# A change to a kernel

A Trainium2 kernel in raw Bass. Each change is traced through the code before it is run; then its result is given, and at the end why.

## The inputs

From the reference program:

~~~python
D_MODEL = 1024
BATCH = 1
SEQ = 1024
DEPTH = 1
DEC_BATCH = 8
DEC_SEQ = 4
PAST_LEN = 4096
PAGE_SIZE = 128
C_CONV = D_MODEL
CONV_WIDTH = 31
N_HEADS = 8
QK_NOPE = 128
QK_ROPE = 64
V_DIM = 128
Q_LORA = 384
KV_LORA = 256
ROPE_THETA = 10000.0
Q_BLOCK = 128
ATTN_SCALE = (QK_NOPE + QK_ROPE) ** -0.5
D_FF = 2816
FFN_CONV_WIDTH = 3
DN_ALPHA = (2.0 * DEPTH) ** 0.25
DN_BETA = (8.0 * DEPTH) ** -0.25
LN_EPS = 1e-5
RMS_EPS = 1e-6
SPLIT_Q = 2 * C_CONV
SPLIT_KV = SPLIT_Q + Q_LORA
SPLIT_KR = SPLIT_KV + KV_LORA
SPLIT_GATE = SPLIT_KR + QK_ROPE
IN_WIDTH = SPLIT_GATE + 2 * D_MODEL
POOL_NUM, POOL_DEN = 5, 4
kernel_name = 'hybrid_conformer_mla_convffn_deepnorm_step'
~~~

The reference program's inputs, by name, type and shape:

~~~text
x_prompt: float32 [1, 1024, 1024]
x_sample: float32 [8, 4, 1024]
cache_kv_latent: float32 [1, 320, 128, 256]
cache_k_rope: float32 [1, 320, 128, 64]
state_conv: float32 [1, 8, 30, 1024]
state_ffn_conv: float32 [1, 8, 2, 5632]
page_table: int32 [8, 32]
w_in: float32 [1, 1024, 4800]
b_in: float32 [1, 4800]
conv_dw_w: float32 [1, 31, 1024]
conv_dw_b: float32 [1, 1024]
conv_ln_g: float32 [1, 1024]
conv_ln_b: float32 [1, 1024]
w_conv_out: float32 [1, 1024, 1024]
q_norm_g: float32 [1, 384]
w_uq: float32 [1, 384, 1536]
kv_norm_g: float32 [1, 256]
w_uk: float32 [1, 256, 8, 128]
w_uv: float32 [1, 256, 8, 128]
w_mla_out: float32 [1, 1024, 1024]
w_mix_out: float32 [1, 1024, 1024]
ln1_g: float32 [1, 1024]
ln1_b: float32 [1, 1024]
w_up: float32 [1, 1024, 5632]
ffn_dw_w: float32 [1, 3, 5632]
ffn_dw_b: float32 [1, 5632]
w_down: float32 [1, 2816, 1024]
ln2_g: float32 [1, 1024]
ln2_b: float32 [1, 1024]
~~~

## The kernel

This version passes the check below. Parts that the changes do not touch are left out, as marked.

~~~python
from contextlib import ExitStack
import numpy as np
import concourse.bass as bass
from concourse import mybir
F32 = mybir.dt.float32
F32R = mybir.dt.float32r
BF16 = mybir.dt.bfloat16
I32 = mybir.dt.int32
ALU = mybir.AluOpType
ACT = mybir.ActivationFunctionType
AX = mybir.AxisListType
P = 128
D = 1024
S = 1024
NB, NT = 8, 4
NS = NB * NT
T = S + NS
CW = 31
FW = 3
H = 8
DN, DR, DV = 128, 64, 128
QL, KL = 384, 256
# ... lines 23 to 30 left out
C_KR = C_KV + KL
C_G = C_KR + DR
NEG = -1.0e30
MT = D // P
CH = T // 3
# ... lines 36 to 39 left out
V_A, V_GL, V_Q, V_KV, V_KR = 0, 8, 16, 19, 21
V_GA, V_GB, V_CB, V_LG, V_LB, V_QG, V_KG, V_FB = 22, 30, 38, 46, 54, 62, 65, 67
# ... lines 42 to 44 left out
def program(nc, A, O):
    ctx = ExitStack()
    with ctx:
        base0 = (nc.sbuf_base + 63) // 64 * 64
        top = nc.sbuf_usable_end
        def at(name, shape, dt, off):
            size = int(np.prod(shape[1:])) * (2 if dt == BF16 else 4)
            assert base0 + off + size <= top, (name, base0 + off + size, top)
            return nc.alloc_sbuf_tensor_at(name, shape, dt, offset=base0 + off)
        def sem(name):
            return ctx.enter_context(nc.semaphore(name))
        ident = at("ident", [P, P], F32, 0)
# ... lines 57 to 64 left out
        RAW, HL = 2, 4
        R0 = 4480
        wraw = at("wraw", [P, RAW, D], F32, R0)
        whi = at("whi", [P, HL, D], F32R, R0 + 8192)
        wlo = at("wlo", [P, HL, D], F32R, R0 + 24576)
# ... lines 70 to 72 left out
        N2 = N1C + MT
# ... lines 74 to 76 left out
        XB = MT * T * 4
# ... lines 78 to 92 left out
        Z = R1 + 4 * XB
# ... lines 94 to 109 left out
        psx = [ctx.enter_context(nc.psum_tensor(f"ps{n}", [P, 3, 512], F32)) for n in "ab"]
        pst = ctx.enter_context(nc.psum_tensor("pst", [P, 2, 512], F32))
# ... lines 112 to 123 left out
        zbuf = at("zbuf", [P, 6, T], F32, X0)
# ... lines 125 to 133 left out
        qnh = at("qnh", [P, 3, T], F32R, Z)
        rq = at("rq", [P, T], F32, Z + 12672)
        qrt2 = at("qrt2", [P, T], F32, X0 + 54912)
        U0 = X0 + 2 * XB
        orow = [at(f"orow{j}", [P, KL + DR], F32, (Z + 25344, Z + 29888)[j]) for j in range(2)]
# ... lines 139 to 142 left out
        qrf = at("qrf", [P, T], F32, X0 + 63360)
        vt = at("vt", [P, H, T], F32, U0)
        pth = at("pth", [P, 8, 2 * P], F32R, U0 + 33792)
# ... lines 146 to 153 stand in the diff
        cnr = at("cnr", [NS, KL], F32, Z + 27136)
        mnew = at("mnew", [H * NT, NB, NS], F32, Z + 28160)
        cnT = at("cnT", [P, 2, NS], F32, Z + 29184)
        krT = at("krT", [P, NS], F32, Z + 29440)
        idx = at("idx", [P, NB, 4], I32, Z + 29568)
        ptb = at("ptb", [P, NB], I32, Z + 29728)
        part = at("part", [P, 4], F32, Z + 29760)
        nmx = at("nmx", [P, 8], F32, Z + 29792)
        rs = at("rs", [P, 8], F32, Z + 29824)
        rr = at("rr", [P, 8], F32, Z + 29856)
        HT = H * NT
        NTL = PAST // P
        cb = [at(f"cb{j}", [P, NTL, KL], F32, X0 + j * 32768) for j in range(2)]
# ... lines 167 to 189 left out
        lfb = at("lfb", [NB, HT], F32, A0 + 52544)
        rfb = at("rfb", [NB, HT], F32, A0 + 52672)
        ffb = at("ffb", [NB, 4, HT], F32, A0 + 52800)
# ... lines 193 to 198 stand in the diff
        ol = at("ol", [P, 2, H, NS], F32, X0 + 65536)
        wuvp = at("wuvp", [P, 2, H * DV], F32, A0 + 16384)
        vth = at("vth", [P, MT, T], F32R, X0)
        vtl = at("vtl", [P, MT, T], F32R, X0 + XB)
        mgh = at("mgh", [P, MT, T], F32R, U0)
# ... lines 204 to 207 left out
        pfx = at("pfx", [P, 2 * FT, NB, FW - 1], F32, Z + 25344)
        x1h = at("x1h", [P, MT, T], F32R, X0 + XB)
        x1l = at("x1l", [P, MT, T], F32R, U0)
# ... lines 211 to 237 left out
        raw_in = [sem(f"w_raw_in{j}") for j in range(RAW)]
        kr_in = sem("w_kr_in")
        hi_done = sem("w_hi_done")
        lo_done = sem("w_lo_done")
        w_used = sem("w_used")
        free = [sem(f"acc_read_{n}") for n in "ab"]
# ... lines 244 to 265 left out
        orow_t = sem("latent_rows_transposed")
        orow_r = sem("latent_rows_read")
        orow_out = [sem(f"latent_rows_out{j}") for j in range(2)]
        hq_in = sem("head_weights_in")
        proj_done = sem("q_projected")
        proj_hi = sem("head_hi_done")
# ... lines 272 to 274 left out
        mx_done = sem("row_max_done")
# ... lines 276 to 281 left out
        o_read = sem("pv_read")
        va_done = sem("first_values_in_psum")
        v_lo = sem("value_lo_done")
        smp_in = sem("sample_tables_in")
# ... lines 286 to 369 left out
        U2 = list(uses)
# ... lines 371 to 400 left out
        def slot3(t, n):
            return t[:, n % t.shape[1], :].rearrange("p (k c) -> p k c", c=P)
# ... lines 403 to 405 left out
        PVB = (0, 1, 1, 0)
        kr_parts = ((0, 64, 0), (64, 32, 32), (96, 32, 0))
# ... lines 408 to 432 left out
        def y_half(t, n, h):
            b = YB[t]
            if b == "A":
# ... lines 436 to 442 left out
            return psx[i % 2][:, i // 2 % 2, 0:CH]
        TURN = [g + (g >= 4) for g in range(8)]
# ... lines 445 to 450 stand in the diff
            def load(n, src):
                sp.wait_ge(lo_done, n + 1)
                sp.dma_start(slot3(wraw, n % RAW), src).then_inc(raw_in[n % RAW], 16)
            for t in range(9):
                if t == 3:
                    load(0, w_in_v[:, :, 0:P])
                if t == 6:
                    load(1, w_in_v[:, :, D:D + P])
                if t >= 4:
                    sp.wait_ge(x_hi, t - 3)
                if t < 8:
                    sp.dma_start(xrow[t % 4][:, :], A["x_prompt"][0, t * P:(t + 1) * P, :]).then_inc(x_in[t % 4], 16)
                else:
                    sp.dma_start(xrow[0][0:NS, :], A["x_sample"].rearrange("b t c -> (b t) c")).then_inc(x_in[0], 16)
                if t == 0:
                    sp.dma_start(ident[:, :], A["c_ident"]).then_inc(c_in, 16)
            row = lambda v: v.rearrange("l (r p) -> (l r) p", p=P)
            rows = [(0, row(A["b_in"][:, 0:C_KR])), (V_GA, row(A["b_in"][:, C_G:])),
# ... lines 469 to 506 left out
            sp.wait_ge(w_used, N1C + HL)
# ... lines 508 to 510 left out
            sp.dma_start(zbuf[:, 0:5, :], z_d[0:5].rearrange("k p n -> p k n")).then_inc(z_in, 16)
            sp.wait_ge(stg_out[1], 16 * (MT + 4))
            sp.dma_start(gab[1][:, :], ga_d[1]).then_inc(ga_in[1], 16)
            sp.dma_start(zbuf[:, 5, :], z_d[5]).then_inc(z_in, 16)
            sp.dma_start(cs[:, :], A["c_rope"]).then_inc(cs_in, 16)
            with sp.Fori(1, MT // 2) as i:
                for t in range(2):
                    sp.wait_ge(lo_done, 2 * i + (N1C + t + 1))
                    sp.dma_start(slot3(wraw, (N1C + t) % RAW), w_co_v[:, :, bass.ds(i * (2 * P) + t * P, P)]
                                 ).then_inc(raw_in[(N1C + t) % RAW], 16)
            uq = A["w_uq"][0].rearrange("(k p) c -> p k c", p=P)
# ... lines 522 to 536 stand in the diff
            wv = lambda name: A[name].rearrange("l (k p) c -> p (l k) c", p=P)
            w_mla_v, w_up_v = wv("w_mla_out"), wv("w_up")
            w_mix_v = wm_d.rearrange("(k p) c -> p k c", p=P)
            w_dn_v = A["w_down"].rearrange("l (k p) c -> p (l k) c", p=P)
            def w_next(n):
                if n < N4:
                    load(n, w_mla_v[:, :, (n - N3) * P:(n - N3 + 1) * P])
                elif n < N5:
# ... lines 545 to 580 left out
            def ffn_load(g, kind):
                n, ns = blk(g, kind)
                sp.wait_ge(lo_done, n + 1)
                if kind in (DOWN0, DOWN1):
                    cols = slice(0, D // 2) if kind == DOWN0 else slice(D // 2, D)
# ... lines 586 to 588 left out
                else:
                    t = kind in (GATE1, VAL1)
                    c = (P if t else 0) + (F if kind in (VAL0, VAL1) else 0)
                    cols = slice(c, c + P) if g == "first" else bass.ds(g[0] * (4 * P) + (c + 2 * P * (1 + g[1])), P)
# ... lines 593 to 622 left out
        def _(act):
# ... lines 624 to 662 left out
            for m in range(MT):
                s = m % 2
                past = lambda t: 1 if m >= CSUM and t % 2 == 0 else 0
                for t in range(4):
# ... lines 667 to 671 left out
                    if t == 0:
# ... lines 673 to 681 left out
                        nc.scalar.activation(split(g_ext[s][:, HALO:]), acc(0), ACT.Identity,
                                             bias=vec[:, m + V_A:m + V_A + 1]).then_inc(free[0], 1)
# ... lines 684 to 687 left out
                    elif t == 1:
                        nc.scalar.activation(split(sg[s][:, :]), acc(1), ACT.Sigmoid,
                                             bias=vec[:, m + V_GL:m + V_GL + 1]).then_inc(free[1], 1)
# ... lines 691 to 731 left out
            def spread(c):
                act.wait_ge(cl_p, CP[f"b{c}"] + 1)
                part = slice(c * CH, (c + 1) * CH)
                nc.scalar.activation(stat[:, part], pst[:, 0, 0:CH], ACT.Copy)
                step(f"br{c}", nc.scalar.activation(s1[:, part], pst[:, 1, 0:CH], ACT.Copy))
            def swish(m):
# ... lines 738 to 740 left out
                step(f"x{m}", nc.scalar.activation(tmp[m % 2][:, :], u[:, m, :], ACT.Silu, scale=vec[:, V_LG + m:V_LG + m + 1],
                                                   bias=vec[:, V_LB + m:V_LB + m + 1]))
# ... lines 743 to 754 left out
            for m in range(MT):
# ... lines 756 to 758 left out
                if m == 5:
# ... lines 760 to 765 left out
                    act.dma_start(O["conv_p"][0, 0], krow[0:HALO, :]).then_inc(krow_out, 16)
                    for b in range(NB):
                        act.dma_start(O["conv_s"][0, b, HALO - NT:, :], krow[HALO + b * NT:HALO + (b + 1) * NT, :]
# ... lines 769 to 777 left out
                    act.dma_start(gab[m % 2][:, :], ga_d[m + 2]).then_inc(ga_in[m % 2], 16)
            def hi_head(h, s):
# ... lines 780 to 791 stand in the diff
                    j = t % 2
# ... lines 793 to 808 stand in the diff
                nc.scalar.activation(sqb[:, k, :], zbuf[:, k if k < 2 else k + 1, :], ACT.Square).then_inc(rms_sq, 1)
            after_ya(1)
            after_ya(2)
            stat_read("skv", 2, rk[:, :], 1.0 / KL, RMS_EPS)
# ... lines 813 to 815 left out
            for k in range(2):
                act.wait_ge(rms_n, k + 1)
                nc.scalar.activation(ckvh[:, k, :], zbuf[:, k, :], ACT.Copy).then_inc(rms_h, 1)
            after_ya(4)
            act.wait_ge(rms_n, 3)
            nc.scalar.activation(kr2[0:DR, :], zbuf[0:DR, 2, :], ACT.Copy).then_inc(rms_h, 1)
# ... lines 822 to 827 stand in the diff
                nc.scalar.activation(qnh[:, k, :], zbuf[:, k + 3, :], ACT.Copy).then_inc(rms_h, 1)
            latent_rows((2, 3))
# ... lines 830 to 841 stand in the diff
                return i if i < 4 else 4 + 2 * (i - 4)
            def act_project(h, s, piece):
                if piece == "rope":
                    act.wait_ge(orow_r, 10)
                    act.wait_ge(qr_t, 3 * h + 3)
                    nc.scalar.activation(qr2[0:DR, :], qrf[0:DR, :], ACT.Copy).then_inc(proj_hi, 1)
                elif piece == "query":
                    act.wait_ge(proj_done, 2 * h + 2)
                    nc.scalar.activation(split(qh[:, :]), acc(1), ACT.Copy, scale=SCALE).then_inc(proj_hi, 1)
                else:
# ... lines 852 to 871 stand in the diff
                    nb = min(4, q + 1 - 4 * g)
                    act.wait_ge(t_done, 12 * h + (cum(q) + g + 4))
                    act.wait_ge(pv_done, 4 * h + (q // 2 + 1))
                    bank = (cum(q) + g) % 2
                    nc.scalar.activation(pth[:, 4 * g:4 * g + nb, (q % 2) * P:(q % 2 + 1) * P],
                                         pst[:, bank, 0:nb * P].rearrange("p (k n) -> p k n", n=P), ACT.Copy
                                         ).then_inc(pt_hi, 1)
            def act_out(h, a_):
# ... lines 880 to 899 stand in the diff
                    act_project(h + 1, 1 - s, "rope")
                    act_project(h + 1, 1 - s, "query")
                act_prob(h, 7)
                if more:
                    act_project(h + 1, 1 - s, "key")
                act_out(h, 3)
            act.sem_inc(o_read, 2)
            for piece in ("rope", "query", "key"):
# ... lines 908 to 916 stand in the diff
            for r in range(4):
                act.wait_ge(ql_t, r + 1)
# ... lines 919 to 926 left out
            def act_exp(b):
                act.wait_ge(mf_done, 3 * b + 3)
                act.wait_ge(spt_done, b + 1)
                nc.scalar.activation(ex[:, 0:1024], pst[:, :, :].rearrange("p r n -> p (r n)"), ACT.Exp,
                                     bias=nmg[:, bass.ds(b, 1)],
                                     accum_out=lsg[:, 0, bass.ds(b, 1)])
                nc.scalar.activation(ex[:, 1024:], sn[:, :], ACT.Exp, bias=nmg[:, bass.ds(b, 1)],
                                     accum_out=lsg[:, 1, bass.ds(b, 1)]).then_inc(ex_done, 1)
# ... lines 935 to 1136 left out
        def _(pool):
# ... lines 1138 to 1198 left out
            for n in range(N1B + 3, N1C):
                lo(n)
            for n in range(N1C, N2):
# ... lines 1202 to 1212 stand in the diff
                if b:
                    pool.wait_ge(ct_done, 8 * (b - 1) + 2 * g + 1)
                pool.indirect_dma_start(kb[:, 8 * g:8 * g + 8, :].rearrange("p t c -> p (t c)"), None, kr_rows,
                                        bass.IndirectOffsetOnAxis(ap=idx[:, b, g:g + 1], axis=0)).then_inc(k_in[g], 16)
            def gather_latent(b, g):
                if b >= 2:
                    pool.wait_ge(spv_done, 2 * (b - 2) + 1 + g // 2)
                pool.indirect_dma_start(cb[b % 2][:, 8 * g:8 * g + 8, :].rearrange("p t c -> p (t c)"), None, kv_rows,
                                        bass.IndirectOffsetOnAxis(ap=idx[:, b, g:g + 1], axis=0)
# ... lines 1222 to 1227 left out
            pool.wait_ge(orow_out[0], 32 * 5)
            pool.wait_ge(orow_out[1], 32 * 4)
# ... lines 1230 to 1288 left out
        def _(dve):
# ... lines 1290 to 1302 left out
            with dve.Fori(0, MT // 2) as i:
                for s in range(2):
# ... lines 1305 to 1325 left out
                    rows = gs_ext[s][:, :, :]
# ... lines 1327 to 1331 left out
                    for k_ in range(CW):
                        for x in range(2):
                            src = g_ext[s][:, k_ + x * 512:k_ + (x + 1) * 512]
# ... lines 1335 to 1342 left out
                        if k_ == 0:
                            after(k)
                            last = link(nc.vector.reduce_sum(um[:, S:], prod[:, :, :, :].rearrange("p b t k -> p (b t) k"),
                                                             axis=AX.X))
# ... lines 1347 to 1445 left out
            def dve_project(h, s, piece):
                if piece == "rope":
                    dve.wait_ge(proj_done, 2 * h + 1)
                    nc.vector.scalar_tensor_tensor(out=split(qrf[0:DR, :]), in0=psx[0][0:DR, :, 0:CH], scalar=SCALE,
                                                   in1=split(cs[0:DR, :]), op0=ALU.mult, op1=ALU.mult).then_inc(qr_t, 1)
                    nc.vector.scalar_tensor_tensor(out=split(qrt[0:DR, :]), in0=psx[0][DR:P, :, 0:CH], scalar=SCALE,
                                                   in1=split(cs[DR:P, :]), op0=ALU.mult, op1=ALU.mult).then_inc(free[0], 1)
                    dve.wait_ge(free[0], 6 * h + (U2[0] + 2))
                    nc.vector.tensor_tensor(qrf[0:DR, :], qrf[0:DR, :], qrt[0:DR, :], ALU.add).then_inc(qr_t, 1)
                    dve.wait_ge(qr_t, 3 * h + 2)
                    for r in (0, DR):
                        last = nc.vector.tensor_copy(qsr[r:r + DR, bass.ds(h, 1), :].rearrange("p o n -> p (o n)"),
# ... lines 1458 to 1488 stand in the diff
                dve.wait_ge(rr_done, 8 * h + (q + 1))
                n = (q + 1) * P
                nc.vector.tensor_scalar(pbuf[q % 3][:, 0:n], pbuf[q % 3][:, 0:n], rr[:, q:q + 1], None,
                                        ALU.mult).then_inc(p_done, 1)
            def dve_prob(h, q):
                for g in range(cum(q + 1) - cum(q)):
                    nb = min(4, q + 1 - 4 * g)
                    dve.wait_ge(pt_hi, 12 * h + (cum(q) + g + 1))
                    cols = slice((q % 2) * P, (q % 2 + 1) * P)
                    nc.vector.tensor_tensor(ptl[:, 4 * g:4 * g + nb, cols],
# ... lines 1499 to 1515 stand in the diff
                dve_prob(h, 6)
                if more:
                    dve_project(h + 1, 1 - s, "rope_lo")
                    dve_project(h + 1, 1 - s, "query")
                dve_prob(h, 7)
                if more:
                    dve_project(h + 1, 1 - s, "key")
            dve.sem_inc(pt_lo, 2)
            dve.wait_ge(orow_r, 10)
            dve.wait_ge(orow_out[0], 32 * 5)
            for piece in ("rope", "rope_lo", "query", "key"):
                dve_project(0, 0, piece)
            dve.wait_ge(smp_in, 16 * 3)
            for g in range(4):
                nc.vector.tensor_scalar(idx[:, :, g], ptb[:, :], 16.0, part[:, g:g + 1],
# ... lines 1531 to 1539 stand in the diff
                                  hbt(qsr[:, :, :].rearrange("p h n -> p (h n)"))).then_inc(ql_c, 1)
            for j in range(2):
                nc.vector.memset(qc[j][DR:P, 2, :], 0.0).then_inc(qc_done, 1)
                nc.vector.memset(qc[j][0:DR, 3, :], 0.0).then_inc(qc_done, 1)
            nc.vector.memset(krT[DR:P, :], 0.0).then_inc(qc_done, 1)
            nc.vector.memset(sn[:, :], NEG).then_inc(qc_done, 1)
            nc.vector.reduce_sum(sel[:, :], ident[:, :].rearrange("p (r q) -> p q r", q=HT), axis=AX.X).then_inc(ql_c, 1)
            dve.wait_ge(ql_p, 1)
            nc.vector.tensor_copy(qlr[:, 1, :], psx[0][:, 1, 0:KL]).then_inc(ql_c, 1)
            dve.wait_ge(ql_p, 2)
            nc.vector.tensor_copy(qall[:, 0, :, :].rearrange("p b (h t) -> p b h t", h=H),
                                  hbt(pst[:, 0, 0:H * NS])).then_inc(ql_c, 1)
            def queries(b, j):
# ... lines 1553 to 1555 left out
                nc.vector.tensor_copy(qc[j][0:DR, 2, :], at_b(qall[0:DR, 2, bass.ds(b, 1), :])).then_inc(qc_done, 1)
# ... lines 1557 to 1671 left out
            def residual(m, cols, c):
                q = ring[f"mix{m}"][0]
                src = acc(q) if c is None else psx[q][:, c, 0:CH]
# ... lines 1675 to 1895 left out
        def _(pe):
# ... lines 1897 to 2026 left out
            wh, wl = slot3(whi, N1B + 3), slot3(wlo, N1B + 3)
# ... lines 2028 to 2034 left out
            last.then_inc(w_used, 1)
            weighed(N1B + 4, "q1", xh, xl)
            pe.wait_ge(cl_s, CS["br2"])
            for m in range(MT):
                last = nc.tensor.transpose(pst[0:KEEP, m // 4, (m % 4) * P:(m % 4 + 1) * P], keep[:, m, :], ident[:, :])
# ... lines 2040 to 2045 left out
            column_sums(ready("skv"), [sqb[:, 0, :]])
            pe.wait_ge(rms_add, 3)
# ... lines 2048 to 2066 stand in the diff
                steps = [(w, x) for wh, wl, xh_, xl_ in pairs for w, x in ((wh, xh_), (wh, xl_), (wl, xh_))]
                for k, (w, x) in enumerate(steps):
                    r = nc.tensor.matmul(out, w, x, start=first and k == 0, stop=last and k == len(steps) - 1)
                return r
            def project(q, wh, wl, k0, c):
                cols = slice(c * CH, (c + 1) * CH)
                return mm3(psx[q][:, c, 0:CH], [(wh[:, k0 + k, :], wl[:, k0 + k, :], qnh[:, k, cols], qnl[:, k, cols])
                                                for k in range(3)])
            def pe_rope(h, s):
                wh, wl = slot3(whi, N2 + 2 * s), slot3(wlo, N2 + 2 * s)
                pe.wait_ge(lo_done, 2 * h + (N2 + RAW + 1))
                pe.wait_ge(free[0], 6 * h + (U2[0] + 1))
# ... lines 2079 to 2081 left out
            def pe_query(h, s, prev=None):
                wh, wl = slot3(whi, N2 + 2 * s), slot3(wlo, N2 + 2 * s)
                pe.wait_ge(free[1], 5 * h + (U2[1] + 1))
                for c in range(3):
                    if c == 2 and prev is not None:
                        pe.wait_ge(o_read, 4 * prev + 5)
                    last = project(1, wh, wl, 0, c)
                last.then_inc(proj_done, 1)
            def pe_key(h, s):
                wh, wl = slot3(whi, N2 + 2 * s), slot3(wlo, N2 + 2 * s)
                pe.wait_ge(free[0], 6 * h + (U2[0] + 2))
                for c in range(2):
# ... lines 2094 to 2110 stand in the diff
                if i == 0:
# ... lines 2112 to 2124 stand in the diff
                                                start=False, stop=True)
                last.then_inc(s_done, 1)
            def pe_prob(h, q):
                pe.wait_ge(p_done, 8 * h + (q + 1))
                for g in range(cum(q + 1) - cum(q)):
                    pe.wait_ge(pt_lo, 12 * h + (cum(q) + g + 1))
                    for k in range(4 * g, min(4 * g + 4, q + 1)):
# ... lines 2132 to 2183 stand in the diff
                if r >= 2:
                    pe.wait_ge(ql_r, r - 1)
                for v in range(4):
                    h, k = 2 * r + v // 2, v % 2
                    last = nc.tensor.transpose(pst[:, r % 2, v * P:(v + 1) * P], wukp[:, k, h * DN:(h + 1) * DN], ident[:, :])
                last.then_inc(ql_t, 1)
            pe.wait_ge(ql_r, 4)
            pe.wait_ge(free[0], U2[0] + 6 * H + 1)
            pe.wait_ge(free[1], U2[1] + 5 * H + 1)
            pe.wait_ge(o_read, 4 * H + 2)
# ... lines 2194 to 2523 left out
    part = 4 * a + np.arange(4)[None, :]
# ... lines 2525 to 2542 left out
~~~

## The check

Each version is built for the chip and then run in the instruction-level simulator with its race detector on. The run must end, and the outputs must be finite and agree with the reference within bounds. A version can fail by a data race, a semaphore race, a deadlock, NaN or inf, wrong values, a read of memory that it has not written, or a refusal by the build. The simulator fills memory that was never written with NaN and refuses most reads of bytes that still belong to an earlier tile. The race detector takes semaphore waits and drains, with what follows from them, as order. Queue order serves between TensorE's matmuls and transposes, except in the row-tile case below; on another engine it does not order a compute instruction's write after an earlier compute instruction's read, whatever the distance. It also counts as data races, when nothing orders them, two engines on one PSUM bank and 32-partition quadrant, reads included; two matmuls from different row tiles of one tiling mode into one bank and quadrant; and two Pool instructions in which different Q7 cores both read or both write the same 16 partitions, the cores being counted from each operand's start partition. A wait on an engine's compute instruction covers its earlier compute instructions. Most reads of SBUF or PSUM bytes last written under another tensor's name are refused, padding included.

## Change 1, to the kernel above

~~~diff
--- before.py
+++ after.py
@@ -146,8 +146,8 @@
         ptl = at("ptl", [P, 8, 2 * P], F32R, U0 + 41984)
         knh = at("knh", [P, S], F32R, U0 + 50176)
         knl = at("knl", [P, S], F32R, U0 + 54272)
-        vh = at("vh", [P, 8, P], F32R, U0 + 58368)
-        vl = at("vl", [P, 8, P], F32R, U0 + 62464)
+        vh = at("vh", [P, 8, 2, P], F32R, U0 + 58368)
+        vl = [x[:, (N2 + 3) % HL, :].rearrange("p (k n) -> p k n", n=P) for x in (whi, wlo)]
         pbuf = [at(f"pbuf{j}", [P, S], F32, (Z + 16896, Z + 20992, Z + 12672)[j]) for j in range(3)]
         qsn = at("qsn", [P, H, NS], F32, Z + 25088)
         qsr = at("qsr", [P, H, NS], F32, Z + 26112)
@@ -193,6 +193,7 @@
         qall = at("qall", [P, 3, NB, HT], F32, A0 + 55552)
         pn = at("pn", [NS, HT], F32, Z + 31904)
         sel = at("sel", [P, HT], F32, Z + 32032)
+        kr8 = at("kr8", [NS, DR], F32, Z + 31904)
         assert N3 % HL == 2
         wukp = at("wukp", [P, 2, H * DN], F32, X0 + 25344)
         wukT = at("wukT", [P, H, 2, P], F32, A0 + 16384)
@@ -445,6 +446,16 @@
         A_CHUNK, A_PAIR, A_ALL = (1, 3, 4, 5, 6, 8, 9, 11), {0: 2, 2: 7, 3: 10}, 11
         V_CHUNK, V_PAIR, V_ALL = (1, 2, 3, 5, 6, 7, 8, 9), {1: 4}, 9
         W = psx[1][:, 2, :]
+        def key_parts(i):
+            n = (i + 1) * P
+            return [(0, n)] if n <= 512 else [(0, n // 2), (n // 2, n)] if i == 4 else [(0, 512), (512, n)]
+        def score_block(i):
+            n = (i + 1) * P
+            if i == 4:
+                return psx[i % 2][:, 0:2, 0:n // 2]
+            return psx[i % 2][:, :, :].rearrange("p b n -> p (b n)")[:, 0:n]
+        def prob_block(i, x):
+            return x.rearrange("p (b n) -> p b n", b=2) if i == 4 else x
         block = ctx.enter_context(nc.Block())
         @block.sync
         def _(sp):
@@ -522,15 +533,19 @@
             uk = A["w_uk"][0].rearrange("(k p) h n -> p k (h n)", p=P)
             uv = A["w_uv"][0].rearrange("(k p) h n -> p k (h n)", p=P)
             HQ = DN + DR
-            with sp.Fori(0, H) as h:
-                sp.wait_ge(lo_done, 2 * h + (N2 + 1))
-                s0, s1_ = slot3(wraw, N2), slot3(wraw, N2 + 1)
-                sp.dma_start(s0[:, 0:3, :], uq[:, :, bass.ds(h * HQ, DN)]).then_inc(raw_in[0], 16)
-                for c, w, f in kr_parts:
-                    sp.dma_start(s0[:, 3:6, c:c + w], uq[:, :, bass.ds(h * HQ + (DN + f), w)]).then_inc(hq_in, 16)
-                sp.dma_start(s0[:, 6:8, :], uk[:, :, bass.ds(h * DN, DN)]).then_inc(hq_in, 16)
-                sp.wait_ge(lo_done, 2 * h + (N2 + 2))
-                sp.dma_start(s1_[:, 0:2, :], uv[:, :, bass.ds(h * DV, DV)]).then_inc(raw_in[1], 16)
+            with sp.Fori(0, H // 2) as i:
+                for s in range(2):
+                    h = 2 * i + s
+                    sp.wait_ge(lo_done, 2 * h + (N2 + 1))
+                    s0, s1_ = slot3(wraw, N2), wraw[:, (N2 + 1) % RAW, 0:4 * P].rearrange("p (k n) -> p k n", k=2)
+                    sp.dma_start(s0[:, 0:3, :], uq[:, :, bass.ds(2 * i * HQ + s * HQ, DN)]).then_inc(raw_in[0], 16)
+                    for c, w, f in kr_parts:
+                        sp.dma_start(s0[:, 3:6, c:c + w], uq[:, :, bass.ds(2 * i * HQ + (s * HQ + DN + f), w)]).then_inc(hq_in, 16)
+                    sp.dma_start(s0[:, 6:8, :], uk[:, :, bass.ds(2 * i * DN + s * DN, DN)]).then_inc(hq_in, 16)
+                    if s == 0:
+                        sp.wait_ge(lo_done, 2 * h + (N2 + 2))
+                        for k in range(2):
+                            sp.dma_start(s1_[:, k, :], uv[:, k, bass.ds(2 * i * DV, 2 * DV)]).then_inc(raw_in[1], 16)
             q, n = ring["ya7"]
             sp.wait_ge(free[q], n + 2)
             sp.dma_start(wukp[:, :, :], uk).then_inc(wuk_in, 16)
@@ -780,12 +795,11 @@
                 act.wait_ge(raw_in[0], 16 * h + 16 * (N2 // RAW + 1))
                 act.wait_ge(hq_in, 64 * h + 64)
                 act.wait_ge(w_used, 2 * h + (N2 + 1))
-                nc.scalar.activation(whi[:, (N2 + 2 * s) % HL, :], wraw[:, 0, :], ACT.Copy).then_inc(hi_done, 1)
-            def hi_head_v(h, s):
-                act.wait_ge(raw_in[1], 16 * h + 16 * (N2 // RAW + 1))
+                nc.scalar.activation(whi[:, (N2 + 2 * s) % HL, :], wraw[:, 0, :], ACT.Copy).then_inc(hi_done, 1 + s)
+            def hi_head_v(h):
+                act.wait_ge(raw_in[1], 16 * h + 16 * (N2 // RAW + 2))
                 act.wait_ge(w_used, 2 * h + (N2 + 2))
-                nc.scalar.activation(whi[:, (N2 + 1 + 2 * s) % HL, 0:2 * P], wraw[:, 1, 0:2 * P], ACT.Copy
-                                     ).then_inc(hi_done, 1)
+                nc.scalar.activation(whi[:, (N2 + 1) % HL, 0:4 * P], wraw[:, 1, 0:4 * P], ACT.Copy).then_inc(hi_done, 1)
             def latent_rows(ts):
                 for t in ts:
                     n = P if t < 8 else NS
@@ -793,16 +807,19 @@
                     act.wait_ge(orow_t, t + 1)
                     if t >= 2:
                         act.wait_ge(orow_out[j], 32 * (t // 2))
-                    if t == 8:
-                        nc.scalar.activation(cnr[:, :], pst[0:n, j, 0:KL], ACT.Copy)
                     nc.scalar.activation(orow[j][0:n, :], pst[0:n, j, 0:KL + DR], ACT.Copy).then_inc(orow_r, 1)
                     act.wait_ge(orow_r, t + 1)
-                    if t < 8:
-                        dc, dk = O["ckv_p"][0, 0, t * P:(t + 1) * P, :], O["kr_p"][0, 0, t * P:(t + 1) * P, :]
-                    else:
-                        dc, dk = (O[x][0].rearrange("b t c -> (b t) c") for x in ("ckv_s", "kr_s"))
+                    dc, dk = O["ckv_p"][0, 0, t * P:(t + 1) * P, :], O["kr_p"][0, 0, t * P:(t + 1) * P, :]
                     act.dma_start(dc, orow[j][0:n, 0:KL]).then_inc(orow_out[j], 16)
                     act.dma_start(dk, orow[j][0:n, KL:]).then_inc(orow_out[j], 16)
+            def latent_rows_of_samples():
+                for k in range(2):
+                    nc.scalar.activation(cnr[:, k * P:(k + 1) * P], pst[0:NS, k, 320:320 + P], ACT.Copy)
+                nc.scalar.activation(kr8[:, :], pst[0:NS, 0, 448:448 + DR], ACT.Copy).then_inc(orow_r, 1)
+                act.wait_ge(orow_r, 9)
+                dc, dk = (O[x][0].rearrange("b t c -> (b t) c") for x in ("ckv_s", "kr_s"))
+                act.dma_start(dc, cnr[:, :]).then_inc(orow_out[0], 16)
+                act.dma_start(dk, kr8[:, :]).then_inc(orow_out[0], 16)
             after_ya(0)
             act.wait_ge(z_in, 32)
             for k in range(5):
@@ -822,6 +839,9 @@
             nc.scalar.activation(kr2[DR:P, :], zbuf[0:DR, 2, :], ACT.Copy).then_inc(rms_h, 1)
             act.wait_ge(krow_out, 16 * (NB + 1))
             latent_rows((0, 1))
+            act.dma_start(mnew[:, :, :], A["c_new"]).then_inc(smp_in, 16)
+            act.dma_start(part[:, :], A["c_part"]).then_inc(smp_in, 16)
+            act.dma_start(ptb[:, :], A["page_table"]).then_inc(smp_in, 16)
             after_ya(5)
             for k in range(3):
                 act.wait_ge(rms_n, k + 4)
@@ -830,12 +850,10 @@
             after_ya(6)
             latent_rows((4, 5))
             hi_head(0, 0)
-            hi_head_v(0, 0)
+            hi_head_v(0)
             after_ya(7)
-            act.dma_start(mnew[:, :, :], A["c_new"]).then_inc(smp_in, 16)
-            act.dma_start(part[:, :], A["c_part"]).then_inc(smp_in, 16)
-            act.dma_start(ptb[:, :], A["page_table"]).then_inc(smp_in, 16)
-            latent_rows((6, 7, 8))
+            latent_rows((6, 7))
+            latent_rows_of_samples()
             nc.scalar.activation(cnT[:, :, :], zbuf[:, 0:2, S:], ACT.Copy)
             nc.scalar.activation(krT[0:DR, :], zbuf[0:DR, 2, S:], ACT.Copy).then_inc(orow_r, 1)
             def cum(i):
@@ -852,20 +870,19 @@
                     act.wait_ge(w_used, 2 * h + (N2 + HL + 1))
                     nc.scalar.activation(knh[:, :].rearrange("p (b n) -> p b n", b=2), psx[0][:, 0:2, :], ACT.Copy
                                          ).then_inc(proj_hi, 1)
-            def act_values(h, half):
+            def act_values(h, i2, r):
                 act.wait_ge(pv_done, 4 * h + 1)
-                if half:
+                if r < 3:
+                    act.wait_ge(va_done, 3 * i2 + (r + 1))
+                else:
                     act.wait_ge(w_used, 2 * h + (N2 + HL + 2))
-                else:
-                    act.wait_ge(va_done, h + 1)
-                nc.scalar.activation(vh[:, 4 * half:4 * half + 4, :].rearrange("p k n -> p (k n)"), psx[half][:, 2, :], ACT.Copy
+                nc.scalar.activation(vh[:, 2 * r:2 * r + 2, :, :].rearrange("p k e n -> p (k e n)"), psx[r % 2][:, 2, :], ACT.Copy
                                      ).then_inc(proj_hi, 1)
             def act_exp_row(h, i):
                 act.wait_ge(mx_done, 8 * h + (i + 1))
                 act.wait_ge(t_done, 12 * h + (cum(i - 2) + 3 if i >= 3 else (1, 3, 1)[i]))
                 n = (i + 1) * P
-                src = psx[i % 2][:, :, :].rearrange("p b n -> p (b n)")[:, 0:n]
-                nc.scalar.activation(pbuf[i % 3][:, 0:n], src, ACT.Exp, bias=nmx[:, i:i + 1],
+                nc.scalar.activation(prob_block(i, pbuf[i % 3][:, 0:n]), score_block(i), ACT.Exp, bias=nmx[:, i:i + 1],
                                      accum_out=rs[:, i:i + 1]).then_inc(free[i % 2], 1)
             def act_prob(h, q):
                 for g in range(cum(q + 1) - cum(q)):
@@ -880,20 +897,19 @@
                 act.wait_ge(pv_done, 4 * h + (a_ + 2))
                 nc.scalar.activation(vt[:, bass.ds(h, 1), a_ * 2 * P:(a_ + 1) * 2 * P].rearrange("p o n -> p (o n)"),
                                      psx[PVB[a_]][:, 2, 0:2 * P], ACT.Copy).then_inc(o_read, 1)
-            def act_head(h, s, more):
+            def act_head(h, s, more, i2):
                 for i in range(8):
                     act_exp_row(h, i)
-                    if i in (1, 2):
-                        if i == 2:
-                            act_prob(h, 0)
-                        act_values(h, i - 1)
-                    if i >= 3:
+                    if i >= 2:
                         act_prob(h, i - 2)
+                    if i <= 3 and s == 0:
+                        act_values(h, i2, i)
                     if i in (4, 6):
                         act_out(h, i // 2 - 2)
-                    if i == 2 and more:
+                    if i == 3 and more:
                         hi_head(h + 1, 1 - s)
-                        hi_head_v(h + 1, 1 - s)
+                        if s:
+                            hi_head_v(h + 1)
                 act_out(h, 2)
                 act_prob(h, 6)
                 if more:
@@ -908,9 +924,9 @@
                 act_project(0, 0, piece)
             with act.Fori(0, H // 2 - 1) as i:
                 for s in range(2):
-                    act_head(2 * i + s, s, True)
-            act_head(H - 2, 0, True)
-            act_head(H - 1, 1, False)
+                    act_head(2 * i + s, s, True, i)
+            act_head(H - 2, 0, True, H // 2 - 1)
+            act_head(H - 1, 1, False, H // 2 - 1)
             act.wait_ge(pv_done, 4 * H + 1)
             hi(N3)
             hi(N3 + 1)
@@ -1202,11 +1218,13 @@
                 lo(n)
             with pool.Fori(0, H // 2) as i:
                 for s in range(2):
-                    for v, w in ((0, D), (1, 2 * P)):
+                    for v, w in ((0, D), (1, 4 * P)):
+                        if s and v:
+                            continue
                         n = N2 + 2 * s + v
                         pool.wait_ge(hi_done, 4 * i + (n + 1))
                         nc.gpsimd.tensor_tensor(wlo[:, n % HL, 0:w], wraw[:, v, 0:w],
-                                                whi[:, n % HL, 0:w].bitcast(F32), ALU.subtract).then_inc(lo_done, 1)
+                                                whi[:, n % HL, 0:w].bitcast(F32), ALU.subtract).then_inc(lo_done, 1 + s)
             kv_rows = A["cache_kv_latent"].rearrange("l g (a r) c -> (l g a) (r c)", r=8)
             kr_rows = A["cache_k_rope"].rearrange("l g (a r) c -> (l g a) (r c)", r=8)
             def gather_rope(b, g):
@@ -1458,31 +1476,33 @@
                                                      qrf[0:DR, S:])
                     last.then_inc(qr_t, 1)
                 elif piece == "rope_lo":
-                    dve.wait_ge(proj_hi, 5 * h + 1)
+                    dve.wait_ge(proj_hi, 5 * h + 2 * s + 1)
                     nc.vector.tensor_tensor(qr2[DR:P, :], qrf[0:DR, :], qr2[0:DR, :].bitcast(F32), ALU.subtract
                                             ).then_inc(qr_lo, 1)
                 elif piece == "query":
-                    dve.wait_ge(proj_hi, 5 * h + 2)
+                    dve.wait_ge(proj_hi, 5 * h + 2 * s + 2)
                     nc.vector.tensor_scalar(qsn[:, bass.ds(h, 1), :].rearrange("p o n -> p (o n)"), psx[1][:, 2, CH - NS:CH],
                                             SCALE, None, ALU.mult)
                     nc.vector.scalar_tensor_tensor(out=split(ql[:, :]), in0=acc(1), scalar=SCALE,
                                                    in1=split(qh[:, :].bitcast(F32)), op0=ALU.mult, op1=ALU.subtract
                                                    ).then_inc(free[1], 1)
                 else:
-                    dve.wait_ge(proj_hi, 5 * h + 3)
+                    dve.wait_ge(proj_hi, 5 * h + 2 * s + 3)
                     nc.vector.tensor_tensor(knl[:, :].rearrange("p (b n) -> p b n", b=2), psx[0][:, 0:2, :],
                                             knh[:, :].bitcast(F32).rearrange("p (b n) -> p b n", b=2), ALU.subtract
                                             ).then_inc(free[0], 1)
-            def dve_values(h, half):
-                dve.wait_ge(proj_hi, 5 * h + (4 + half))
-                rows = slice(4 * half, 4 * half + 4)
-                nc.vector.tensor_tensor(vl[:, rows, :].rearrange("p k n -> p (k n)"), psx[half][:, 2, :],
-                                        vh[:, rows, :].bitcast(F32).rearrange("p k n -> p (k n)"), ALU.subtract
-                                        ).then_inc(v_lo, 1)
+            def dve_values(h, r):
+                dve.wait_ge(proj_hi, 5 * h + (4 + r))
+                rows = slice(2 * r, 2 * r + 2)
+                for e in range(2):
+                    last = nc.vector.tensor_tensor(vl[e][:, rows, :],
+                                                   psx[r % 2][:, 2, :].rearrange("p (k e n) -> p e k n", k=2, e=2)[:, e, :, :],
+                                                   vh[:, rows, e, :].bitcast(F32), ALU.subtract)
+                last.then_inc(v_lo, 1)
             def dve_max(h, i):
                 dve.wait_ge(s_done, 8 * h + (i + 1))
-                src = psx[i % 2][:, :, :].rearrange("p b n -> p (b n)")[:, 0:(i + 1) * P]
-                nc.vector.reduce_max(nmx[:, i:i + 1], src, axis=AX.X, negate=True).then_inc(mx_done, 1)
+                nc.vector.reduce_max(nmx[:, i:i + 1], score_block(i), axis=AX.XY if i == 4 else AX.X, negate=True
+                                     ).then_inc(mx_done, 1)
             def dve_scale(h, q):
                 dve.wait_ge(free[q % 2], 5 * h + (U2[1] + 3 + q // 2) if q % 2 else 6 * h + (U2[0] + 4 + q // 2))
                 nc.vector.reciprocal(rr[:, q:q + 1], rs[:, q:q + 1]).then_inc(rr_done, 1)
@@ -1499,17 +1519,15 @@
                                             pst[:, (cum(q) + g) % 2, 0:nb * P].rearrange("p (k n) -> p k n", n=P),
                                             pth[:, 4 * g:4 * g + nb, cols].bitcast(F32), ALU.subtract
                                             ).then_inc(pt_lo, 1)
-            def dve_head(h, s, more):
+            def dve_head(h, s, more, i2):
                 for i in range(8):
                     dve_max(h, i)
                     if i:
                         dve_scale(h, i - 1)
-                    if i == 1:
-                        dve_values(h, 0)
                     if i >= 2:
                         dve_prob(h, i - 2)
-                    if i == 2:
-                        dve_values(h, 1)
+                    if 1 <= i <= 4 and s == 0:
+                        dve_values(h, i - 1)
                 dve_scale(h, 7)
                 if more:
                     dve_project(h + 1, 1 - s, "rope")
@@ -1531,9 +1549,9 @@
                                         ALU.mult, ALU.add).then_inc(idx_done, 1)
             with dve.Fori(0, H // 2 - 1) as i:
                 for s in range(2):
-                    dve_head(2 * i + s, s, True)
-            dve_head(H - 2, 0, True)
-            dve_head(H - 1, 1, False)
+                    dve_head(2 * i + s, s, True, i)
+            dve_head(H - 2, 0, True, H // 2 - 1)
+            dve_head(H - 1, 1, False, H // 2 - 1)
             dve.wait_ge(pv_done, 4 * H + 1)
             hbt = lambda x: x.rearrange("p (h b t) -> p b h t", h=H, b=NB)
             nc.vector.tensor_copy(qall[:, 2, :, :].rearrange("p b (h t) -> p b h t", h=H),
@@ -2048,19 +2066,22 @@
             column_sums(ready("sq"), [sqb[:, 2, :]])
             def latent_rows(ts):
                 for t in ts:
-                    n = P if t < 8 else NS
-                    j = t % 2
+                    cols, j = slice(t * P, (t + 1) * P), t % 2
                     if t >= 2:
                         pe.wait_ge(orow_r, t - 1)
                     for k in range(2):
-                        nc.tensor.transpose(pst[0:n, j, k * P:(k + 1) * P], zbuf[:, k, t * P:t * P + n], ident[:, :])
-                    nc.tensor.transpose(pst[0:n, j, KL:KL + DR], zbuf[0:DR, 2, t * P:t * P + n], ident[0:DR, 0:DR]
-                                        ).then_inc(orow_t, 1)
+                        nc.tensor.transpose(pst[:, j, k * P:(k + 1) * P], zbuf[:, k, cols], ident[:, :])
+                    last = nc.tensor.transpose(pst[:, j, KL:KL + DR], zbuf[0:DR, 2, cols], ident[0:DR, 0:DR])
+                    if t >= 6:
+                        last = nc.tensor.transpose(pst[0:NS, j, 320:320 + P], zbuf[:, j, S:], ident[:, :])
+                    if t == 6:
+                        last = nc.tensor.transpose(pst[0:NS, j, 448:448 + DR], zbuf[0:DR, 2, S:], ident[0:DR, 0:DR])
+                    last.then_inc(orow_t, 1)
             for m in range(3, MT):
                 weighed(N1C + m, f"ya{m}", sh, sl)
                 if m >= 4:
                     pe.wait_ge(rms_n, 3)
-                    latent_rows(((0, 1), (2, 3), (4, 5), (6, 7, 8))[m - 4])
+                    latent_rows(((0, 1), (2, 3), (4, 5), (6, 7))[m - 4])
             def cum(i):
                 return i if i < 4 else 4 + 2 * (i - 4)
             def mm3(out, pairs, first=True, last=True):
@@ -2094,17 +2115,21 @@
                     cols = slice(c * 512, (c + 1) * 512)
                     last = mm3(psx[0][:, c, :], [(wh[:, 6 + k, :], wl[:, 6 + k, :], ckvh[:, k, cols], ckvl[:, k, cols])
                                                  for k in range(2)])
-                last.then_inc(w_used, 1)
-            def pe_values(h, s, half):
-                wh, wl = slot3(whi, N2 + 1 + 2 * s), slot3(wlo, N2 + 1 + 2 * s)
-                if not half:
+                last.then_inc(w_used, 1 + s)
+            def pe_values(h, i2, r):
+                wh, wl = (x[:, (N2 + 1) % HL, 0:4 * P].rearrange("p (k n) -> p k n", k=2) for x in (whi, wlo))
+                if r == 0:
                     pe.wait_ge(lo_done, 2 * h + (N2 + RAW + 2))
                     pe.wait_ge(o_read, 4 * h + 2)
-                for t in range(4 * half, 4 * half + 4):
+                elif r == 1:
+                    pe.wait_ge(free[1], 5 * h + (U2[1] + 2))
+                else:
+                    pe.wait_ge(v_lo, 4 * i2 + (r - 1))
+                for t in (2 * r, 2 * r + 1):
                     cols = slice(t * P, (t + 1) * P)
-                    last = mm3(psx[half][:, 2, (t % 4) * P:(t % 4 + 1) * P],
+                    last = mm3(psx[r % 2][:, 2, (t % 2) * 2 * P:(t % 2 + 1) * 2 * P],
                                [(ckvh[:, k, cols], ckvl[:, k, cols], wh[:, k, :], wl[:, k, :]) for k in range(2)])
-                last.then_inc(w_used if half else va_done, 1)
+                last.then_inc(w_used if r == 3 else va_done, 1)
             def pe_scores(h, i):
                 q = i % 2
                 pe.wait_ge(free[q], 5 * h + (U2[1] + 2 + i // 2) if q else 6 * h + (U2[0] + 3 + i // 2))
@@ -2112,13 +2137,12 @@
                     pe.wait_ge(free[1], 5 * h + (U2[1] + 2))
                     pe.wait_ge(qr_lo, h + 1)
                 cols = slice(i * P, (i + 1) * P)
-                for c in range(i // 4 + 1):
-                    n = min(512, (i + 1) * P - c * 512)
-                    ks = slice(c * 512, c * 512 + n)
+                for c, (k0, k1) in enumerate(key_parts(i)):
+                    ks, n = slice(k0, k1), k1 - k0
                     out = psx[q][:, c, 0:n]
                     mm3(out, [(qh[:, cols], ql[:, cols], knh[:, ks], knl[:, ks])], last=False)
                     nc.tensor.matmul(out, qr2[:, cols], kr2[:, ks], start=False, stop=False)
-                    diag = c == i // 4
+                    diag = k1 == (i + 1) * P
                     last = nc.tensor.matmul(out, qr2[:, cols], krl[:, ks], start=False, stop=not diag)
                     if diag:
                         last = nc.tensor.matmul(psx[q][:, c, n - P:n], identb[:, :], maskb[:, :],
@@ -2132,52 +2156,59 @@
                         last = nc.tensor.transpose(pst[:, (cum(q) + g) % 2, (k % 4) * P:(k % 4 + 1) * P],
                                                    pbuf[q % 3][:, k * P:(k + 1) * P], ident[:, :])
                     last.then_inc(t_done, 1)
-            def pe_out(h, a_):
+            def pe_out(h, s, i2, a_):
                 pe.wait_ge(pt_lo, 12 * h + (cum(2 * a_ + 2) + 2))
                 if a_ < 2:
-                    pe.wait_ge(v_lo, 2 * h + 2)
+                    pe.wait_ge(v_lo, 4 * i2 + 4)
+                    pe.wait_ge(o_read, 4 * h + 2)
                 else:
                     pe.wait_ge(o_read, 4 * h + (4 if a_ == 2 else 3))
                 k_last = 2 * a_ + 1
                 for k in range(k_last + 1):
                     c0 = P if k == k_last else 0
-                    last = mm3(psx[PVB[a_]][:, 2, c0:2 * P], [(vh[:, k, :], vl[:, k, :], pth[:, k, c0:],
+                    last = mm3(psx[PVB[a_]][:, 2, c0:2 * P], [(vh[:, k, s, :], vl[s][:, k, :], pth[:, k, c0:],
                                                                ptl[:, k, c0:])], first=k == 0, last=k == k_last)
                 last.then_inc(pv_done, 1)
-            def pe_head(h, s, more):
+            def pe_head(h, s, more, i2, first=False):
                 for i in range(8):
-                    if i == 3:
-                        pe_values(h, s, 1)
+                    if i == 3 and s == 0:
+                        pe_values(h, i2, 2)
                     pe_scores(h, i)
-                    if i == 1:
-                        pe_values(h, s, 0)
+                    if i <= 1 and s == 0 and not first:
+                        pe_values(h, i2, i)
                     if i >= 2:
                         pe_prob(h, i - 2)
+                    if i == 3 and s == 0:
+                        pe_values(h, i2, 3)
                     if i in (4, 6):
-                        pe_out(h, i // 2 - 2)
+                        pe_out(h, s, i2, i // 2 - 2)
                 if more:
                     pe.wait_ge(o_read, 4 * h + 3)
                     pe_rope(h + 1, 1 - s)
-                pe_out(h, 2)
+                pe_out(h, s, i2, 2)
                 pe_prob(h, 6)
                 if more:
                     pe_query(h + 1, 1 - s, h)
                 pe_prob(h, 7)
                 if more:
                     pe_key(h + 1, 1 - s)
-                pe_out(h, 3)
+                pe_out(h, s, i2, 3)
             pe.wait_ge(rms_l, 6)
-            pe.wait_ge(orow_r, 9)
             pe.sem_inc(t_done, 3)
             pe.sem_inc(pv_done, 1)
             pe_rope(0, 0)
             pe_query(0, 0)
             pe_key(0, 0)
-            with pe.Fori(0, H // 2 - 1) as i:
+            pe.wait_ge(orow_r, 9)
+            for r in range(2):
+                pe_values(0, 0, r)
+            for h in range(2):
+                pe_head(h, h, True, 0, first=True)
+            with pe.Fori(1, H // 2 - 1) as i:
                 for s in range(2):
-                    pe_head(2 * i + s, s, True)
-            pe_head(H - 2, 0, True)
-            pe_head(H - 1, 1, False)
+                    pe_head(2 * i + s, s, True, i)
+            pe_head(H - 2, 0, True, H // 2 - 1)
+            pe_head(H - 1, 1, False, H // 2 - 1)
             pe.wait_ge(wuk_in, 16)
             pe.wait_ge(pt_lo, 12 * H + 2)
             for r in range(4):
~~~

### Trace

1. Hunks in order.
- `vh` becomes `[P, 8, 2, P]`; `vl` becomes views of `whi`/`wlo` slot `(N2 + 3) % HL`.
- `kr8` is new at Z+31904.
- `key_parts`, `score_block` and `prob_block` re-split the row-4 scores.
- SP: two value DMAs per pair of heads into `wraw` slot 1.
- ACT: `hi_done` increment `1 + s`, `hi_head_v` once per pair, sample latents, table DMAs moved earlier, `act_values` in four quarters.
- Pool: value lo once per pair, increment `1 + s`.
- DVE: `proj_hi` counts, four value quarters, `AX.XY`.
- PE: sample transposes packed into t=6 and t=7, values once per pair, `pe_out` waits, first pair peeled.

2. Space and slots. `vh` is 8·2·128·4 = 8192 bytes, U0+58368 to U0+66560, exactly the old `vh` plus `vl`. `assert N3 % HL == 2` with 16 steps for the heads gives N2 % 4 = 2. Head hi/lo slots are 2 and 0, values use slot 3, and `vl` takes the freed slot 1. Each slot holds 1024 elements, so `[P, 8, 128]` fits.

3. Does anyone else use slot 1 while `vl` lives? Its last matmul user is weight N2-1, issued on PE before the values. DVE writes after `proj_hi`, which follows `va_done` from PE, so that use is over. Of the weights, N3+3 is the next to take the slot. `w_used` alone would admit it at key 7, but ACT first runs `act.wait_ge(pv_done, 4 * H + 1)`. The initial 1 plus 32 outputs makes 33, so every PV read is complete. Closed for the weights.

4. Weight counts, relative to N2.
- `hi_done`: head 0 → 1, value 0 → 2, head 1 (+2) → 4. Pool waits 1, 2, 3; then 5, 6, 7.
- `lo_done` starts at 2: 3, 4, 6, then 7, 8, 10. SP waits 1 and 2 for pair 0, 3 for head 1 (met by head 0's lo), 5 and 6 for head 2 and its values (met at 6), 7 for head 3. PE rope waits 3, 5, 7 for heads 0, 1, 2; values wait 4 and 8.
- `w_used` starts at 4: key 0 → 5, value 0 → 6, key 1 → 8, key 2 → 9. `hi_head(2)` needs 5, `hi_head_v(2)` needs 6, `hi_head(3)` needs 7. ACT's key waits are 5, 7, 9.
All are met by the intended producer, and a pair still totals 4, so the later counts stand. Is an increment of 2 legal on a compute instruction? The Trainium skill's overview says compute semaphores increment by 1. Whether the builder refuses 2 is not shown; some doubt remains.

5. `raw_in[1]`: two DMAs give 32 per pair. `hi_head_v(h)` waits `16 * h + 16 * (N2 // RAW + 2)`, so h=0 needs both and h=2 needs 32 more. The full total is awaited, as the skill's DMA page requires. The view `[P, 2, 256]` agrees with `uv[:, k, ds(2*i*DV, 2*DV)]`, and 4·P elements are split by both ACT and Pool.

6. `proj_hi`: an even head gives 3 + 4, an odd one 3, total 10 per pair. Odd waits `5h + 2s + 1` give 8 for h=1, after 7. Values wait 4..7. `va_done` runs 1, 2, 3 per pair and `v_lo` 4 per pair, matching `4 * i2 + 4`.

7. Is there a cycle in an even head? PE: values 0 and 1, scores 2, prob 0, values 2 (needs `v_lo` 1), scores 3, prob 1, values 3 (needs `v_lo` 2), scores 4, prob 2, out 0 (needs `v_lo` 4). ACT copies quarters at i=0..3. DVE subtracts them at i=1..4. DVE values 0 at i=1 needs max 1, exp 0 and ACT's copy of quarter 0. Values 1 at i=2 needs ACT prob 0, which PE issues before values 2. ACT values 2 then waits on PE values 2, already releasable. DVE max 3 follows scores 3; values 2 at i=3 follows ACT prob 1, fed by PE prob 1 before values 3. DVE i=4 needs scores 4, after values 3, and ACT prob 2, fed by PE prob 2 before out 0. Out 0 then gets `v_lo` 4. No cycle. Later pairs interleave scores 0, values 0, scores 1, values 1, with the same edges.

8. PSUM bank 2. r=0 waits `o_read` 4h+2 (base 2), all previous PV copies; the rope readers of psx[0] ended before `pe_key`. r=1 waits `free[1]` at U2+2, after DVE's query read. r=2 and r=3 wait for the DVE read two quarters back, and DVE itself follows the ACT read. Out 0 follows quarter 2, out 1 quarter 3; odd heads get the added `o_read` 4h+2. Scores occupy banks 0 and 1 only. Within a bank, two 256-column groups run one after the other, so the PSUM page's rule on `first_mm` clearing a bank harms no open group.

9. `vh` reuse: ACT waits `pv_done` 4h+1, so the previous pair is finished; DVE's `vl` write follows by `proj_hi`. PE reads `vh[:, k, s, :]` and `vl[s]` after `v_lo`. The DVE slice `(k e n)` indexed by e gives `[P, 2, 128]` on all three operands, with one PSUM input. Legal.

10. Row 4: 640 keys become (0,320) and (320,640) in banks 0 and 1. The mask goes to columns 192:320 of bank 1, keys 512..639. Max reads `psx[0][:, 0:2, 0:320]` over XY; exp writes the same order into `pbuf`, with the accumulator along the free elements. Other rows give the old partition of keys.

11. Latents. PE t=6 adds samples k=0 at columns 320:448 and rope at 448:512 of bank 0; t=7 adds k=1 in bank 1. 512 floats fit the bank. ACT waits `orow_t` 8 before reading both. `orow_r` reaches 9 on `kr8` and 10 on `krT`, matching its waits. PE's next pst write follows `orow_r` 9; the rope, query and key now ahead of that wait write psx. `orow_out[0]` is 4·32 + 2·16 = 160, equal to `32 * 5`.

12. Does `kr8` collide? It covers Z+31904..32160, over `pn` and `sel`. `sel` is written by DVE after `orow_out[0]` 160, so the DMA has read it. The writer of `pn` is left out, but it belongs to the sample phase past the heads. `cnr` and `kr8` are written before their DMAs under their own names, with the wait on 9 covering all three copies.

13. The moved table DMAs write Z+28160..29184 and Z+29728..29776 after `krow_out` is complete and the first two orow rows are in use. `orow0` ends at 26624 and `orow1` starts at 29888, so neither overlaps. Whether an earlier tensor of the left-out lines is live there until ya7 cannot be read off; this is the main open place.

14. Forecast: no fault follows from the printed lines. The riskiest new access is `vl` in `whi`/`wlo` slot 1, closed for the weights by `act.wait_ge(pv_done, 4 * H + 1)`. Residual risks are the table DMAs' earlier destination, which would be a race, and the increment by 2. The version should pass.

Verdict before the run: it passes the check (chance of passing: 77 in 100).

### Result

The version deadlocked.

~~~text
DeadlockException: Deadlock detected!
simulate(): machine quiescent with 8 timeline(s) still parked — deadlock:
  Core 0: PE waits for DVE, DVE waits for ACT, ACT waits for PE.
  The program has branches, so an instruction said to be still to come may never run.
  Core 0: PE is stuck at I-8684 (EventSemaphore, just before kernel.py:2090): value_lo_done (Sem169) is 3 and must be >= 4. DVE I-4246 (TensorTensor, kernel.py:1498) adds 1 on each pass of its loop, and DVE is stuck in that loop at I-4300; 7 more instructions would add to it.
  Core 0: DVE is stuck at I-4300 (TensorTensor, kernel.py:1518): prob_hi_done (Sem164) is 2 and must be >= 3. ACT I-1358 (Activation, kernel.py:893) adds 1 on each pass of its loop, and ACT is stuck in that loop at I-1410; 47 more instructions would add to it.
  Core 0: ACT is stuck at I-1410 (Activation, kernel.py:893): pv_done (Sem166) is 1 and must be >= 2. PE I-8690 (Matmult, kernel.py:2090) would add 1, but comes 6 instructions after I-8684, where PE is stuck; 23 more instructions would add to it.
  Core 0: PL is stuck at I-2973 (TensorTensor, kernel.py:1226): w_hi_done (Sem120) is 50 and must be >= 51. ACT I-1398 (Activation, kernel.py:798) adds 2 on each pass of its loop, and ACT is stuck in that loop at I-1410; 37 more instructions would add to it.
  Core 0: SP is stuck at I-14421 (FusedRegOps, just before kernel.py:541): w_lo_done (Sem121) is 52 and must be >= 53. PL I-2973 (TensorTensor
~~~

## Why change 1 failed

Another version passed the same check. Against the failing version:

~~~diff
--- before.py
+++ after.py
@@ -1524,10 +1524,10 @@
                     dve_max(h, i)
                     if i:
                         dve_scale(h, i - 1)
+                    if 1 <= i <= 4 and s == 0:
+                        dve_values(h, i - 1)
                     if i >= 2:
                         dve_prob(h, i - 2)
-                    if 1 <= i <= 4 and s == 0:
-                        dve_values(h, i - 1)
                 dve_scale(h, 7)
                 if more:
                     dve_project(h + 1, 1 - s, "rope")
~~~

The cycle closes in head 0, at row 4. `pe_out` for `a_` 0 waits `pe.wait_ge(v_lo, 4 * i2 + 4)`, that is 4, and `v_lo` is 3. The fourth increment comes from `dve_values(h, 3)`, which at i=4 stands after `dve_prob(h, i - 2)`, that is `dve_prob(0, 2)`. That call waits `pt_hi` for 0 + cum(2) + 0 + 1 = 3, which `act_prob(0, 2)` would supply. But `act_prob` first waits `act.wait_ge(pv_done, 4 * h + (q // 2 + 1))`, which is 2 for q=2, because blocks 2 and 3 reuse the `pth` halves that output 0 still reads. `pv_done` holds only the initial 1; the second comes from the very `pe_out` that PE cannot start. The message prints all three values: 3 against 4, 2 against 3, 1 against 2.

The repair moves `dve_values` ahead of `dve_prob`. From ACT, quarter 3 then needs nothing later than `act_values` at i=3, which ACT issues before `act_prob(0, 2)`, so `v_lo` reaches 4 and the cycle is gone: a cure. The old kernel had its last value half at i=2, ahead of `dve_prob(h, 2)`.

By the code's own waits, a chip would hang as well, since each engine waits for an increment behind another's stuck instruction; not run there.

The trace in hindsight. Step 7 went wrong. It closed quarter 3 with "ACT prob 2, fed by PE prob 2 before out 0", taking the transposes as the only thing `act_prob` needs. Its second wait, `act.wait_ge(pv_done, 4 * h + (q // 2 + 1))`, is printed; for q=2 it asks for output 0, which the same step had just made depend on `v_lo` 4. Writing both waits beside the order in `dve_head` shows the cycle.

Step 2's slots are borne out. ACT, stuck in `act_prob(0, 2)` at i=4, has already issued `hi_head(1, 1)` at i=3, so by step 4's counts `hi_done` 50 is N2 + 4 and `lo_done` 52 is N2 + 6: N2 is 46, and N2 % 4 is 2. Pool's 51 is then its wait for head 2, and SP's 53 its wait for head 3. N3 − N2 = 16 was assumed, not printed. For the weights, step 3's conclusion holds too, as `hi(N3)` and `hi(N3 + 1)` both follow the `pv_done` wait.

Step 4's doubt about an increment by 2 was no refusal: the build went through, and the passing version keeps it.

To carry over. When work is split into later pieces on an engine's queue and a consumer waits for the last piece, list every wait of the instructions ahead of that piece, buffer-reuse waits included, and check that none of them needs the consumer itself.
